# A change to a kernel

A Trainium2 kernel in Tile. Each change is traced through the code before it is run; then its result is given, and at the end why.

## The inputs

From the reference program:

~~~python
D_MODEL = 1024
BATCH = 1
SEQ = 256
DEPTH = 2
CHUNK = 64
N_A_LAYERS = DEPTH // 2
N_B_LAYERS = DEPTH - N_A_LAYERS
GMLP_BLOCK = 128
GMLP_WIDTH = D_MODEL
GMLP_GROUPS = 8
GMLP_GROUP_DIM = GMLP_WIDTH // GMLP_GROUPS
N_HEADS = 16
HEAD_DIM = D_MODEL // N_HEADS
LEFT_CHUNKS = 8
BAND = (LEFT_CHUNKS + 1) * CHUNK
PAD = LEFT_CHUNKS * CHUNK
REL_CLIP = 128
REL_SIZE = 2 * REL_CLIP + 1
D_FF = ((8 * D_MODEL // 3 + 127) // 128) * 128
CONV_WIDTH = 3
EPS = 1e-6
NEG_INF = -1e30
PLE_DIM = 256
SB_HEADS = 8
SB_HEAD_DIM = 64
SB_WIDTH = SB_HEADS * SB_HEAD_DIM
RW_HEADS = 8
RW_HEAD_DIM = 64
RW_WIDTH = RW_HEADS * RW_HEAD_DIM
RW_DECAY_LORA = 64
RW_AAA_LORA = 64
RW_GATE_LORA = 160
RW_GN_EPS = 64e-5
RW_IN = 3 * RW_WIDTH + RW_DECAY_LORA + RW_AAA_LORA + RW_GATE_LORA
HYB_IN = 3 * SB_WIDTH + RW_IN
HYB_OUT = SB_WIDTH + RW_WIDTH
MLA_HEADS = 16
MLA_NOPE = 64
MLA_ROPE = 32
MLA_V = 64
MLA_Q_RANK = 384
MLA_KV_RANK = 256
MLA_DOWN = MLA_Q_RANK + MLA_KV_RANK + MLA_ROPE
def setup_inputs(seed=0):
    out = dict(first_inputs(seed))
    for name, value in second_inputs(seed + 1).items():
        if name != "x":
            out[name + "_2"] = value
    return out
def setup_inputs(seed=0):
    import zlib
    import numpy as np
    out = dict(_drawn_inputs(seed))
    spreads = {}
    factors = {'a_v_norm_g': 5.007,
     'a_b_s': 7.592,
     'kv_norm_g': 8.0,
     'b_norm_g': 8.0,
     'f_conv_b': 5.26,
     'ffn_conv_b_2': 8.0,
     'ple_gate_norm_2': 5.866,
     'rw_a0_2': 4.227,
     'rw_k_k_2': 2.999,
     'rw_ln_w_2': 3.168,
     'rw_ln_b_2': 8.0,
     'mla_q_norm_2': 8.0,
     'mla_kv_norm_2': 5.198}
    for name, (base, spread) in spreads.items():
        noise = np.random.default_rng([zlib.crc32(name.encode()), seed]).standard_normal(out[name].shape)
        drawn = base * np.exp(spread * noise) if base else spread * noise
        out[name] = __import__('jax').numpy.asarray(drawn.astype(out[name].dtype))
    for name, factor in factors.items():
        out[name] = (out[name] * factor).astype(out[name].dtype)
    return out
~~~

## The kernel

This version passes the check below. Parts that the changes do not touch are left out, as marked.

~~~python
import math
from collections import deque
from contextlib import ExitStack, contextmanager
import numpy as np
import concourse.bass as bass
import concourse.tile as tile
from concourse import mybir
F32 = mybir.dt.float32
F32R = mybir.dt.float32r
I32 = mybir.dt.int32
AF = mybir.ActivationFunctionType
ALU = mybir.AluOpType
AX = mybir.AxisListType
PSUM = bass.MemoryType.PSUM
P = 128
S = 256
D = 1024
KD = D // P
FF = 2816
KF = FF // P
CT = 8
LOOK = 2
NEG = -1e30
EPS = 1e-6
# ... lines 25 to 45 left out
NVEC = _n
def _shape_consts():
# ... lines 48 to 77 left out
    cols = np.zeros((P, 8), f)
    cols[:, 0] = inv[i % 16]
    for e, (c0, s0) in enumerate(((64, 96), (32, 0))):
        ph, a, one = np.zeros(P), np.zeros(P), np.ones(P)
# ... lines 82 to 84 left out
        one[c0:c0 + 32] = 0.0
        one[s0:s0 + 32] = 0.0
        cols[:, 1 + 3 * e], cols[:, 2 + 3 * e], cols[:, 3 + 3 * e] = ph, a, one
    c["rope"] = cols
    return c
CONSTS = _shape_consts()
CGROUP = {
    "c0": ["ident", "ones", "hones"],
    "c1": ["sbmask", "anti", "bones", "sel", "reset", "gmask", "amask", "eye64", "lev4", "lev5"],
# ... lines 94 to 107 stand in the diff
        self.nchunks = nchunks
        self.spec = []
        self.chunks = {}
        self.n = 0
        pool = lambda name, bufs, **k: ctx.enter_context(tc.tile_pool(name=name, bufs=bufs, **k))
        self.cp = pool("cp", 1)
        self.hp = pool("hp", 1)
        self.raw = pool("raw", 4)
# ... lines 116 to 121 stand in the diff
        self.pst = pool("pst", 2, space=PSUM)
        self.pso = pool("pso", 1, space=PSUM)
        self.turn = 0
        self.cst = {}
        self.drp = pool("drp", 1, space=bass.MemoryType.DRAM)
# ... lines 127 to 129 left out
    def t(self, pool, shape, tag, dt=F32, **k):
        return pool.tile(shape, dt, tag=tag, name=self.uid(tag), **k)
    def pg(self, shape=(P, 512)):
        return self.t(self.psg, list(shape), "g")
    def ps(self, shape):
        return self.t(self.pss, list(shape), "s")
    def pt(self, shape):
        return self.t(self.pst, list(shape), "t")
    def po(self, shape):
        return self.t(self.pso, list(shape), "o")
    def pa(self, shape=(P, 512)):
        self.turn ^= 1
        return (self.ps if self.turn else self.pt)(shape)
    def mm(self, out, lhsT, rhs, start=True, stop=True):
        self.nc.tensor.matmul(out, lhsT=lhsT, rhs=rhs, start=start, stop=stop, skip_group_check=True)
    def load_consts(self, pool, group):
# ... lines 146 to 149 left out
        for n in CGROUP[group]:
            k = CONSTS[n].shape[1]
            self.cst[n] = ct[:, o:o + k]
            o += k
    def col(self, name, idx=(0,), j=0):
        o = VOFF[name, idx] + j
        return self.vec[:, o:o + 1]
    def cols(self, name, idx=(0,), n=KD):
        o = VOFF[name, idx]
        return self.vec[:, o:o + n]
    def _chunk(self, c):
        if c in self.chunks or c >= self.nchunks:
            return
        nc = self.nc
        raw = self.t(self.raw, [P, CT * P], "raw")
# ... lines 165 to 171 stand in the diff
            nc.vector.tensor_tensor(lo[:, sl], raw[:, sl], hi[:, sl].bitcast(F32), ALU.subtract)
        self.chunks[c] = (hi, lo)
    def w(self, name, idx, k0, cols, n=1):
        i = len(self.spec)
        c, o = divmod(i, CT)
        assert o + n <= CT
        for k in range(c, c + 1 + LOOK):
            self._chunk(k)
        for k in range(n):
            self.spec.append((name, idx, k0, cols(k) if callable(cols) else cols))
        hi, lo = self.chunks[c]
        return hi[:, o * P:(o + n) * P], lo[:, o * P:(o + n) * P]
    def gemm_tile(self, X, ps, name, idx, cols, first=True, k0=0):
        n = len(X)
        for k, (xh, xl) in enumerate(X):
            wh, wl = self.w(name, idx, k0 + k * P, cols)
            self.mm(ps, wh, xh, start=first and k == 0, stop=False)
            self.mm(ps, wh, xl, start=False, stop=False)
            self.mm(ps, wl, xh, start=False, stop=k == n - 1)
    def gemm_rows(self, X, ps2, name, idx, c0, ks=None):
        n = len(X)
        for k in range(*(ks or (0, n))):
            xh, xl = X[k]
            wh, wl = self.w(name, idx, k * P, lambda j: ((c0 + j * P, P),), 4)
            for t in range(2):
                ts = slice(t * P, t * P + P)
                self.mm(ps2[t], xh[:, ts], wh, start=k == 0, stop=False)
# ... lines 199 to 220 stand in the diff
        self.nc.scalar.activation(xh, src, AF.Copy)
        self.nc.vector.tensor_tensor(xl, src, xh.bitcast(F32), ALU.subtract)
        return xh, xl
    def newton(self, x, n, out=None):
        v, sp = self.nc.vector, self.sp
        i = self.t(sp, [P, n], f"nwi{n}", I32)
        j = self.t(sp, [P, n], f"nwj{n}", I32)
        v.tensor_scalar(i, x.bitcast(I32), 1, None, ALU.logical_shift_right)
        v.tensor_scalar(j, i, -1.0, MAGIC, ALU.mult, ALU.add)
        y = j.bitcast(F32)
        a = self.t(sp, [P, n], f"nwa{n}")
        b = self.t(sp, [P, n], f"nwb{n}")
        ys = [self.t(sp, [P, n], f"nwy{n}_{k}") for k in range(3)]
        if out is not None:
            ys[2] = out
        for k in range(3):
            v.scalar_tensor_tensor(a, y, -0.5, y, ALU.mult, ALU.mult)
            v.tensor_tensor(b, a, x, ALU.mult)
            v.scalar_tensor_tensor(ys[k], b, 1.5, y, ALU.add, ALU.mult)
# ... lines 240 to 262 stand in the diff
        dg = self.t(sp, [P, 2, P], "dg")
        for t in range(2):
            nc.vector.tensor_scalar(dg[:, t], self.cst["ident"], rT[:, t:t + 1], None, ALU.mult)
        ps = self.pa([P, S])
        self.mm(ps, self.cst["ones"], dg.rearrange("p a b -> p (a b)"))
        rb = self.t(sp, [P, S], "rb", bufs=4)
        nc.scalar.copy(rb, ps)
        return rb
    def add_h(self, i, ps):
        self.nc.vector.tensor_tensor(self.h[i], ps, self.h[i], ALU.add)
    def proj_residual(self, X, name, idx):
        for i in range(KD):
            ps = self.pg([P, S])
            self.gemm_tile(X, ps, name, idx, ((i * P, P),))
# ... lines 277 to 299 stand in the diff
                ps2 = [self.pg() for _ in range(2)]
                self.gemm_rows(X, ps2, "a_w_in", (0,), D + hf * 512)
                for t in range(2):
                    o = vt[t][:, hf * 512:hf * 512 + 512]
                    a.activation(o, ps2[t], AF.Gelu_apprx_tanh, scale=rT[:, t:t + 1])
                    sq = self.t(p, [P, 512], "vsq")
                    a.activation(sq, o, AF.Square, accum_out=ss[:, hf, t:t + 1])
            x = self.t(p, [P, 2], "vms")
            x2 = self.t(p, [P, 2], "vms2")
            v.tensor_tensor(x, ss[:, 0], ss[:, 1], ALU.add)
            v.tensor_scalar(x2, x, 1.0 / D, EPS, ALU.mult, ALU.add)
            rv = self.newton(x2, 2)
# ... lines 312 to 316 left out
            def gate(g):
                ps = self.pa([P, 2, P])
                for n in range(2):
                    self.mm(ps[:, n], vt[n][:, g * P:g * P + P], ws[:, g])
                s1 = self.t(p, [P, 2, P], "gs1")
                for n in range(2):
                    v.scalar_tensor_tensor(s1[:, n], ps[:, n], self.col("a_v_norm_g", (0,), g), bs[:, g], ALU.mult, ALU.add)
                s2 = self.t(p, [P, S], "gs2")
                v.tensor_tensor(s2, s1.rearrange("p a b -> p (a b)"), us[g], ALU.mult)
                G.append(self.split_plain(s2))
            us = []
            for i in range(KD):
                ps = self.pg([P, S])
                self.gemm_tile(X, ps, "a_w_in", (0,), ((i * P, P),))
                u0 = self.t(p, [P, S], "u0")
                v.tensor_tensor(u0, ps, rb, ALU.mult)
                u = self.t(p, [P, S], "u", bufs=8)
                a.activation(u, u0, AF.Gelu_apprx_tanh)
                us.append(u)
                if i >= 4:
                    gate(2 * (i - 4))
                    gate(2 * (i - 4) + 1)
            self.proj_residual(G, "a_w_out", (0,))
# ... lines 340 to 355 stand in the diff
                ps = self.pg([P, S])
                self.gemm_tile(Xk, ps, "w_kv", (), ((i * P, P),))
                k = self.t(p, [P, S], "k", bufs=3)
                v.tensor_tensor(k, ps, rb, ALU.mult)
                ps = self.pg([P, S])
                self.gemm_tile(Xq, ps, "b_w_q", (0,), ((i * P, P),))
                q = self.t(p, [P, S], "q", bufs=3)
                v.scalar_tensor_tensor(q, ps, 0.125, rb, ALU.mult, ALU.mult)
# ... lines 364 to 368 left out
                W = [self.softmax_head(p, q[r], k[r], bias[:, 2 * (i % 2) + e])
                     for e, r in enumerate((slice(0, 64), slice(64, 128)))]
                self.pv_heads(p, W, [[x[:, i * P + 64 * e:i * P + 64 * e + 64] for x in vv] for e in range(2)],
                              O, (0, 1, 2), "wt", 4)
            self.proj_residual(O, "b_w_o", (0,))
    def softmax_head(self, p, q, k, bias):
        nc = self.nc
        v, a = nc.vector, nc.scalar
        ps = self.ps([P, 384])
# ... lines 378 to 383 left out
        parts = (slice(0, 128), slice(128, 384))
        for i, c in enumerate(parts):
            v.tensor_tensor_reduce(s[:, c], ps[:, c], bias[:, c], -1.0, 3e38, ALU.add, ALU.min, m[:, i:i + 1])
        for i, c in enumerate(parts):
            a.activation(e[:, c], s[:, c], AF.Exp, bias=m[:, i:i + 1], scale=-1.0, accum_out=l[:, i:i + 1])
        rl = self.t(p, [P, 2], "rl", bufs=4)
        v.reciprocal(rl, l)
        pn = self.t(p, [P, 384], "pn", bufs=4)
# ... lines 392 to 398 stand in the diff
            pt = self.pt([P, 384])
            for b, s in enumerate(order):
                nc.tensor.transpose(pt[:, b * P:b * P + P], w[:, s * P:s * P + P], self.cst["ident"])
            wt = self.t(p, [P, 384], tag, bufs=bufs)
            nc.scalar.copy(wt, pt)
            wts.append(wt)
        po = self.po([P, S])
        for b in range(2):
            for e in range(2):
                r = slice(64 * e, 64 * e + 64)
                if b == 0:
# ... lines 410 to 422 stand in the diff
            H = []
            for i in range(KF):
                ps = self.pg([P, 2, S])
                for j in range(2):
                    self.gemm_tile(X, ps[:, j], "f_w_in", (l,), (((j * KF + i) * P, P),), first=j == 0)
                pad = pads[i % 3]
                v.tensor_tensor(pad[:, :, 2:], ps, rb.unsqueeze(1).to_broadcast([P, 2, S]), ALU.mult)
                cc = []
                for j in range(2):
                    cw = lambda k: self.col("f_conv_w", (l, k), j * KF + i)
                    c0 = self.t(p, [P, S], "c0", bufs=3)
                    a.activation(c0, pad[:, j, 2:], AF.Identity, bias=self.col("f_conv_b", (l,), j * KF + i), scale=cw(2))
                    c1 = self.t(p, [P, S], "c1", bufs=3)
                    v.scalar_tensor_tensor(c1, pad[:, j, 1:S + 1], cw(1), c0, ALU.mult, ALU.add)
                    c2 = self.t(p, [P, S], "c2", bufs=4)
                    v.scalar_tensor_tensor(c2, pad[:, j, 0:S], cw(0), c1, ALU.mult, ALU.add)
                    cc.append(c2)
                sg = self.t(p, [P, S], "sg")
                a.activation(sg, cc[1], AF.Silu)
                H.append(self.hidden(p, sg, cc[0]))
            self.proj_residual(H, "f_w_down", (l,))
    def hidden(self, p, x, y):
        pr = self.t(p, [P, S], "pr", bufs=3)
        self.nc.vector.tensor_tensor(pr, x, y, ALU.mult)
        hh = self.t(p, [P, S], "hh", F32R, bufs=KF)
        hl = self.t(p, [P, S], "hl", F32R, bufs=KF)
# ... lines 449 to 473 stand in the diff
            H = []
            for i in range(KF):
                ps = self.pg([P, 2, S])
                for j in range(2):
                    self.gemm_tile(X, ps[:, j], "ffn_w_in_2", (l,), (((j * KF + i) * P, P),), first=j == 0)
                pad = pads[i % 3]
                v.tensor_tensor(pad[:, :, 2:], ps, rb.unsqueeze(1).to_broadcast([P, 2, S]), ALU.mult)
                cw = lambda k: self.col("ffn_conv_w_2", (l, k), i)
                c0 = self.t(p, [P, S], "c0", bufs=3)
                a.activation(c0, pad[:, 1, 2:], AF.Identity, bias=self.col("ffn_conv_b_2", (l,), i), scale=cw(2))
                c1 = self.t(p, [P, S], "c1", bufs=3)
                v.scalar_tensor_tensor(c1, pad[:, 1, 1:S + 1], cw(1), c0, ALU.mult, ALU.add)
                c2 = self.t(p, [P, S], "c2", bufs=3)
                v.scalar_tensor_tensor(c2, pad[:, 1, 0:S], cw(0), c1, ALU.mult, ALU.add)
# ... lines 488 to 498 stand in the diff
        for i in range(KD):
            ps = self.pg([P, S])
            self.gemm_tile(X, ps, "ple_w_proj_2", (l,), ((i * P, P),))
            e = self.t(p, [P, S], "ple_e", bufs=KD)
            a.copy(e, ps)
            E.append(e)
        rT, rb = self.stats(E, D)
        rh = self.t(p, [P, S], "ple_rh")
        v.tensor_scalar(rh, rb, 0.5, None, ALU.mult)
        for i in range(KD):
            v.scalar_tensor_tensor(E[i], E[i], self.col("ple_norm_2", (l,), i), rh, ALU.mult, ALU.mult)
        return E
# ... lines 511 to 518 stand in the diff
            z = self.t(p, [P, S], "ple_z")
            v.tensor_tensor(z, ps, rb, ALU.mult)
            th = self.t(p, [P, S], "ple_t")
            a.activation(th, z, AF.Tanh, scale=0.5)
# ... lines 523 to 535 stand in the diff
        one = lambda name, *sh: self.t(p, list(sh), name, bufs=1)
        c64 = lambda x: x.rearrange("p (c t) -> p c t", t=64)
        half = lambda e: slice(64 * e, 64 * e + 64)
        lora, g2a = b2(512), b2(512)
        g2b = self.t(p, [32, 512], "b2", bufs=NB2)
        for x, n in ((lora, "lora"), (g2a, "g2a"), (g2b, "g2b")):
            a.dma_start(out=x, in_=d[n])
        hw0, ha0, hka, omk = (one(n, P, 4) for n in ("hw0", "ha0", "hka", "omk"))
        v.tensor_scalar(hw0, self.cols("rw_w0_2", n=4), 0.5, None, ALU.mult)
# ... lines 545 to 553 stand in the diff
            g.memset(x[:, 129:130], 1.0)
        E = one("E", P, 4, 4, 65)
        g.memset(E[:, :, :, 0:1], 1.0)
# ... lines 557 to 559 left out
        for i, x in enumerate((dY, dZ)):
# ... lines 561 to 563 left out
        SV = one("SV", P, 4, 4, 2, 64)
        RW0 = 1536
# ... lines 566 to 594 stand in the diff
            v.tensor_scalar(s, s, 0.5, 0.5, ALU.mult, ALU.add)
            R["gl"][i] = s
        def lora_(j):
            js = slice(j * P, j * P + P)
            ps = self.pa([P, S])
            self.mm(ps, lora[0:64, js], R["tw"])
            th = tm()
            a.activation(th, ps, AF.Tanh, scale=0.5, bias=hw0[:, j:j + 1])
            lw = tm()
            v.tensor_scalar(lw, th, -0.5 * CDEC, -0.5 * CDEC, ALU.mult, ALU.add)
            L = tm()
            v.tensor_tensor_scan(L, cst["reset"], lw, 0.0, ALU.mult, ALU.add)
            a.activation(E[:, j, :, 1:65], c64(L), AF.Exp)
            en = f1()
            a.activation(en, L, AF.Exp, scale=-1.0)
            R["ENL"][j] = en
            ps = self.pa([P, S])
            self.mm(ps, lora[64:128, js], R["wal"][64:128])
            ta = f1()
            a.activation(ta, ps, AF.Tanh, scale=0.5, bias=ha0[:, j:j + 1])
            R["TA"][j] = ta
        def kn(j):
            if j == 0:
                R["psn"] = self.po([P, 2, 8])
            sq = tm()
# ... lines 620 to 622 left out
        def knf():
# ... lines 624 to 626 left out
        def prep(j):
# ... lines 628 to 647 left out
        def gp(j):
# ... lines 649 to 651 left out
            for e in range(2):
                ps = self.pa([P, 4, P])
# ... lines 654 to 657 left out
                r2 = half(1 - e)
                v.tensor_tensor(gb[r2], ps[r2, :, 0:64], gm(0)[r2], ALU.mult)
                R["GR"][j, e] = gr
            R["GB"][j] = gb
        bc8 = lambda m: cst[m].unsqueeze(1).to_broadcast([P, 8, 64])
        def am(q):
            ps = self.pa([P, 8, 64])
# ... lines 665 to 671 left out
                (nc.sync, a)[e].dma_start(out=dA[:, e, 8 * q:8 * q + 8], in_=na[half(e)])
            R["MA"][q] = b2(8, 64)
# ... lines 674 to 680 stand in the diff
                (nc.sync, a)[tb % 2].dma_start(out=IA[tb * 32:tb * 32 + 32], in_=blk(dA, tb))
            tf = tp.rearrange("p t s -> p (t s)")
            for t in range(1, 16):
                x = tf[:, 0:t * t].rearrange("p (c s) -> p c s", c=t)
                v.tensor_tensor(x, IA[:, t, 0:t].unsqueeze(1).to_broadcast([P, t, t]),
                                T[:, 0:t, 0:t].rearrange("p s c -> p c s"), ALU.mult)
                v.tensor_reduce(T[:, t, 0:t], x, AX.X, ALU.add)
            v.tensor_copy(TT, T.rearrange("p t s -> p s t"))
            for tb in range(4):
                nc.sync.dma_start(out=blk(dY, tb), in_=T[tb * 32:tb * 32 + 32])
                a.dma_start(out=blk(dZ, tb), in_=TT[tb * 32:tb * 32 + 32])
# ... lines 692 to 696 left out
        def pairs(lhs, rhs):
            ps = self.pa([P, 8, 64])
# ... lines 699 to 705 left out
            v.tensor_tensor(R["W"][q], ps, bc8(f"lev{l}"), ALU.mult)
# ... lines 707 to 715 left out
        def val(j):
# ... lines 717 to 739 left out
        def bv(q):
# ... lines 741 to 748 left out
        def bt(e, i):
# ... lines 750 to 776 left out
        def cs_(c):
# ... lines 778 to 781 left out
            s1 = tm(P, 4, 64)
# ... lines 783 to 801 left out
        def gn(j):
            y = R["y"][j // 2][:, j % 2]
            ps = self.pa([P, S])
            self.mm(ps, cst["bones"], y)
            yc = f1()
            v.scalar_tensor_tensor(yc, ps, -1.0 / 64, y, ALU.mult, ALU.add)
            R["YC"][j] = yc
        def gv(j):
            if j == 0:
                R["psv"] = self.po([P, 2, 8])
            sq = tm()
            a.activation(sq, R["YC"][j], AF.Square)
            for t in range(2):
                self.mm(R["psv"][:, t, 2 * j:2 * j + 2], sq[:, t * P:t * P + P], cst["hones"])
        def gvf():
            x = self.t(p, [P, 16], "kn")
            v.tensor_scalar(x, R["psv"].rearrange("p a b -> p (a b)"), 1.0 / 64, 64e-5, ALU.mult, ALU.add)
            R["rv"] = self.rows(p, self.newton(x, 16))
        def ob(j):
            ps = self.pa([P, S])
            self.mm(ps, cst["sel"][0:8, j * P:j * P + P], R["rv"])
            yn = tm()
            v.tensor_tensor(yn, ps, R["YC"][j], ALU.mult)
            y2 = tm()
# ... lines 826 to 832 stand in the diff
            q = f1()
            v.scalar_tensor_tensor(q, ps, 0.125, rb, ALU.mult, ALU.mult)
            R["qa"][j] = q
        def kv(o, k):
            if k == 0:
                R["ps2"] = [self.pg() for _ in range(2)]
                self.align(4)
            self.gemm_rows(X, R["ps2"], "hyb_w_in_2", (0,), 512 + 512 * o, (k, k + 1))
            if k == KD - 1:
                R["kv"][o] = []
                for t in range(2):
                    x = b2(512)
                    a.activation(x, R["ps2"][t], AF.Copy, scale=rT[:, t:t + 1])
                    R["kv"][o].append(x)
        def jk(j):
            ps = self.pa([P, S])
            for t in range(2):
                self.mm(ps[:, (1 - t) * P:(2 - t) * P], R["kv"][0][t][:, j * P:j * P + P], cst["anti"])
            x = f1()
# ... lines 852 to 859 left out
        def sz(j, e):
            ps = self.ps([P, 384])
            self.mm(ps[:, 0:128], R["qa"][j][half(e), 0:P], R["kr"][j][half(e), P:S])
            self.mm(ps[:, 128:384], R["qa"][j][half(e), P:S], R["kr"][j][half(e)])
            th = st()
            a.activation(th, ps, AF.Tanh, scale=0.5)
            sg = st()
            v.scalar_tensor_tensor(sg, th, 1.0, cst["sbmask"], ALU.add, ALU.mult)
            b = st()
            v.tensor_scalar(b, sg, -1.0, 1.0, ALU.mult, ALU.add)
# ... lines 870 to 872 left out
            w = st()
            v.tensor_tensor(w[:, 0:128], sg[:, 0:128], ex[:, 0:128], ALU.mult)
            v.tensor_tensor(w[:, 128:384], sg[:, 128:384], ex[:, 129:385], ALU.mult)
            R["ST"][j, e] = w
        OA = []
# ... lines 878 to 884 stand in the diff
                name, *args = step.split(".")
                env[name](*(int(x) for x in args))
        self.proj_residual(OA + [R["OB"][j] for j in range(4)], "hyb_w_out_2", (0,))
    def rows(self, p, r):
        ps = self.pa([8, S])
        for t in range(2):
            self.nc.tensor.transpose(ps[:, t * P:t * P + P], r[:, t * 8:t * 8 + 8], self.cst["ident"])
        o = self.t(p, [8, S], "rows", bufs=1)
        self.nc.scalar.copy(o, ps)
        return o
# ... lines 895 to 901 stand in the diff
        pi = self.t(p, [P, S], "pos", I32, bufs=1)
        a.dma_start(out=pi, in_=d["pos"].partition_broadcast(P))
        pf = self.t(p, [P, S], "posf", bufs=1)
        v.tensor_copy(pf, pi)
        rc = cst["rope"]
# ... lines 907 to 918 left out
        for ci, cc in enumerate((C1, C2, C3)):
            r1 = self.t(p, [P, S], f"red{ci}", bufs=1)
            v.scalar_tensor_tensor(r1, kf2, -cc, r0, ALU.mult, ALU.add)
            r0 = r1
        tabs = []
        for e in range(2):
            x = self.t(p, [P, S], "rx0")
            v.tensor_scalar(x, r0, rc[:, 1 + 3 * e:2 + 3 * e], None, ALU.add)
            for cmp, sg in ((ALU.is_gt, -1.0), (ALU.is_lt, 1.0)):
# ... lines 928 to 930 left out
                v.tensor_tensor(x2, x, m, ALU.add)
# ... lines 932 to 934 left out
            s = self.t(p, [P, S], "rx3")
            a.activation(s, y, AF.Sin)
# ... lines 937 to 958 stand in the diff
        self.mm(psk, cst["kmap"][0:64], km)
        krot = self.t(p, [P, S], "krot", bufs=1)
        a.copy(krot, psk)
        tq = []
        for e in range(2):
            t = self.t(p, [P, S], f"tq{e}", bufs=1)
            v.scalar_tensor_tensor(t, tabs[e], 1.0 / math.sqrt(96.0), rqb, ALU.mult, ALU.mult)
            tq.append(t)
        vv = [self.t(p, [P, D], "vv") for _ in range(2)]
        self.align(4)
        for hf in range(2):
            ps2 = [self.pg() for _ in range(2)]
            n = len(Xkv)
            for k, (xh, xl) in enumerate(Xkv):
                wh, wl = self.w("mla_w_ukv_2", (0,), k * P,
                                lambda j: tuple(((8 * hf + 2 * j + u) * P + 64, 64) for u in range(2)), 4)
                for t in range(2):
                    ts = slice(t * P, t * P + P)
                    self.mm(ps2[t], xh[:, ts], wh, start=k == 0, stop=False)
                    self.mm(ps2[t], xl[:, ts], wh, start=False, stop=False)
# ... lines 979 to 981 left out
        O = []
        for i in range(KD):
# ... lines 984 to 986 left out
            for e in range(2):
                r = slice(64 * e, 64 * e + 64)
                r2 = slice(64 - 64 * e, 128 - 64 * e)
# ... lines 990 to 993 left out
            W = []
            for e in range(2):
# ... lines 996 to 1002 left out
                W.append(self.softmax_head(p, q, kh[e], cst["causal"]))
            self.pv_heads(p, W, [[x[:, i * P + 64 * e:i * P + 64 * e + 64] for x in vv] for e in range(2)],
                          O, (0, 1, 2), "wt", 4)
        self.proj_residual(O, "mla_w_o_2", (0,))
    def finish(self):
        nc = self.nc
        with self.phase("finish", 1) as p:
            rT, rb = self.stats(self.h, D)
            for i in range(KD):
                o = self.t(p, [P, S], "out", bufs=4)
                nc.vector.scalar_tensor_tensor(o, self.h[i], self.col("final_norm_2", (), i), rb, ALU.mult, ALU.mult)
                nc.sync.dma_start(out=self.d["out"][i], in_=o)
    def run(self, stages=("gmlp", "f0", "att", "f1", "hyb", "g0", "mla", "g1")):
        self.begin()
        if "gmlp" in stages:
            self.gmlp()
        if "f0" in stages:
            self.ffn1(0)
        if "att" in stages:
            self.attention_block1()
# ... lines 1023 to 1041 stand in the diff
        else:
            self.finish()
def pack_weights(inputs, spec, nchunks):
    wall = np.zeros((nchunks, P, CT, P), np.float32)
    for i, (name, idx, k0, pieces) in enumerate(spec):
        if name is None:
# ... lines 1048 to 1051 left out
        c, o = divmod(i, CT)
        at = 0
        for c0, n in pieces:
# ... lines 1055 to 1057 left out
    return wall.reshape(nchunks, P, CT * P)
def pack_inputs(inputs):
# ... lines 1060 to 1062 left out
    vec = np.zeros((P, NVEC), f)
# ... lines 1064 to 1078 left out
    of = inputs["b_rel_bias"][0][:, np.clip(q + P - k, -128, 128) + 128]
# ... lines 1080 to 1088 left out
def build(nc, inputs, stages=None, nchunks=NCH):
# ... lines 1090 to 1095 left out
    with tile.TileContext(nc) as tc:
        with ExitStack() as ctx:
            net = Net(ctx, tc, d, nchunks)
# ... lines 1099 to 1111 left out
~~~

## The check

Each version is built for the chip and then run in the instruction-level simulator with its race detector on. The run must end, and the outputs must be finite and agree with the reference within bounds. A version can fail by a data race, a semaphore race, a deadlock, NaN or inf, wrong values, a read of memory that it has not written, or a refusal by the build. The simulator fills memory that was never written with NaN and refuses most reads of bytes that still belong to an earlier tile. Tile gives a tile its slot at its first write; tiles of one tag take their slots in the order in which the code first writes them, while other ready work may be reordered; a deadlock over slots is found when the kernel is built.

## Change 1, to the kernel above

~~~diff
--- before.py
+++ after.py
@@ -94,14 +94,36 @@
     "c2": ["causal", "kmap", "rope"],
 }
 HYB_ORDER = """
-kx.0 kx.1 kx.2 kx.3 wal kn.0 kn.1 kn.2 kn.3 rx.0 lora_.0 rx.1 lora_.1 rx.2 knf lora_.2 rx.3 lora_.3
-prep.0 vx.0 prep.1 qa.0 vx.1 prep.2 qa.1 vx.2 prep.3 gp.0 qa.2 gp.1 am.0 qa.3 gp.2 vx.3 gp.3 am.1 inv16
-kv.0.0 val.0 kv.0.1 val.1 kv.0.2 val.2 kv.0.3 val.3 kv.0.4 bv.0 kv.0.5 bv.1 kv.0.6 kv.0.7 bt.0.0 bt.1.0 gl.0 bt.0.1 bt.1.1 gl.1 jk.0 jk.1 jk.2 jk.3
+kx.0 kx.1 wal kn.0 kn.1 kn.2 kn.3 rx.0 lora_.0 lora_.1 knf hu rx.1 lora_.2 lora_.3
+prep.0 prep.1 vx.0 qa.0 prep.2 qa.1 prep.3 gp.0 qa.2 gp.1 am.0 qa.3 gp.2 vx.1 gp.3 am.1 inv16
+kv.0.0 val.0 kv.0.1 val.1 kv.0.2 val.2 kv.0.3 val.3 kv.0.4 bv.0 kv.0.5 bv.1 kv.0.6 kv.0.7 bt.0.0 bt.1.0 gl bt.0.1 bt.1.1 jk.0 jk.1 jk.2 jk.3
 kv.1.0 sz.0.0 kv.1.1 sz.0.1 kv.1.2 kv.1.3 gt.0 kv.1.4 gt.1 kv.1.5 gt.2 kv.1.6 gt.3 kv.1.7 jv.0 jv.1
 sz.1.0 lw_.4.0 sz.1.1 lw_.4.1 ly.0 ly.1 lz.0 lz.1 sp.0 lw_.5.0 sp.1 lw_.5.1 sz.2.0 lz.0 lz.1
 ck.0 sz.2.1 ct.0 cs_.0 cy.0 ck.1 sz.3.0 ct.1 cs_.1 sp.2 cy.1 ck.2 sz.3.1 ct.2 cs_.2 cy.2 ck.3 sp.3 ct.3 cy.3
 gn.0 gn.1 gn.2 gn.3 gv.0 gv.1 gv.2 gv.3 gvf ob.0 ob.1 ob.2 ob.3
 """
+class Sums:
+    def __init__(self, net, tag="sqa"):
+        self.net, self.tag, self.acc = net, tag, None
+    def add(self, h, scale=1.0):
+        net = self.net
+        sq = net.t(net.sp, [P, S], "sq")
+        net.nc.scalar.activation(sq, h, AF.Square, scale=scale)
+        if self.acc is not None:
+            a2 = net.t(net.sp, [P, S], self.tag)
+            net.nc.vector.tensor_tensor(a2, self.acc, sq, ALU.add)
+            sq = a2
+        self.acc = sq
+    def total(self, ps):
+        for t in range(2):
+            self.net.mm(ps[:, t:t + 1], self.acc[:, t * P:t * P + P], self.net.cst["ones"][:, 0:1])
+    def mean(self, dim):
+        net = self.net
+        ps = net.pa([P, 2])
+        self.total(ps)
+        x = net.t(net.sp, [P, 2], "msq")
+        net.nc.vector.tensor_scalar(x, ps, 1.0 / dim, EPS, ALU.mult, ALU.add)
+        return x
 class Net:
     def __init__(self, ctx, tc, d, nchunks):
         self.ctx, self.tc, self.nc, self.d = ctx, tc, tc.nc, d
@@ -116,6 +138,7 @@
         self.whp = pool("whp", 3)
         self.wlp = pool("wlp", 3)
         self.sp = pool("sp", 2)
+        self.xp = pool("xp", KD)
         self.side = 0
         self.psg = pool("psg", 3, space=PSUM)
         self.pss = pool("pss", 2, space=PSUM)
@@ -165,7 +188,7 @@
         nc.sync.dma_start(out=raw, in_=self.d["wall"][c])
         hi = self.t(self.whp, [P, CT * P], "whi", F32R)
         lo = self.t(self.wlp, [P, CT * P], "wlo", F32R)
-        q = 512
+        q = CT * P
         for s in range(CT * P // q):
             sl = slice(s * q, s * q + q)
             nc.scalar.activation(hi[:, sl], raw[:, sl], AF.Copy)
@@ -199,22 +222,27 @@
                 self.mm(ps2[t], xl[:, ts], wh, start=False, stop=False)
                 self.mm(ps2[t], xh[:, ts], wl, start=False, stop=k == n - 1)
     @contextmanager
-    def phase(self, name, xbufs):
+    def phase(self, name, xbufs=1):
         self.side ^= 1
         with self.tc.tile_pool(name=name, bufs=2, side="right" if self.side else "left", reuse_waits="tile") as p:
             self.p, self.xbufs = p, xbufs
             yield p
-    def xtile(self):
-        return (self.t(self.p, [P, S], "xh", F32R, bufs=self.xbufs),
-                self.t(self.p, [P, S], "xl", F32R, bufs=self.xbufs))
-    def split(self, tiles, gains):
-        nc, X = self.nc, []
-        for i, h in enumerate(tiles):
-            xh, xl = self.xtile()
-            nc.scalar.activation(xh, h, AF.Copy, scale=gains[:, i:i + 1])
-            nc.vector.scalar_tensor_tensor(xl, h, gains[:, i:i + 1], xh.bitcast(F32), ALU.mult, ALU.subtract)
-            X.append((xh, xl))
-        return X
+    def xtile(self, own=True):
+        if own:
+            return [self.t(self.p, [P, S], n, F32R, bufs=self.xbufs) for n in ("xh", "xl")]
+        return [self.t(self.xp, [P, S], n, F32R) for n in ("xh", "xl")]
+    def split(self, h, gain, own=True):
+        xh, xl = self.xtile(own)
+        self.nc.scalar.activation(xh, h, AF.Copy, scale=gain)
+        self.nc.vector.scalar_tensor_tensor(xl, h, gain, xh.bitcast(F32), ALU.mult, ALU.subtract)
+        return xh, xl
+    def enter(self, gains):
+        sums, X = Sums(self), []
+        for i, h in enumerate(self.h):
+            X.append(self.split(h, gains[:, i:i + 1], False))
+            sums.add(h)
+        rT = self.newton(sums.mean(D), 2)
+        return X, rT, self.bcast(rT)
     def split_plain(self, src, xh=None, xl=None):
         if xh is None:
             xh, xl = self.xtile()
@@ -240,23 +268,10 @@
             y = ys[k]
         return y
     def stats(self, tiles, dim):
-        nc, sp = self.nc, self.sp
-        acc = None
+        sums = Sums(self)
         for h in tiles:
-            sq = self.t(sp, [P, S], "sq", bufs=3)
-            nc.scalar.activation(sq, h, AF.Square)
-            if acc is None:
-                acc = sq
-            else:
-                a2 = self.t(sp, [P, S], "sqa")
-                nc.vector.tensor_tensor(a2, acc, sq, ALU.add)
-                acc = a2
-        ps = self.pa([P, 2])
-        for t in range(2):
-            self.mm(ps[:, t:t + 1], acc[:, t * P:t * P + P], self.cst["ones"][:, 0:1])
-        x = self.t(sp, [P, 2], "msq")
-        nc.vector.tensor_scalar(x, ps, 1.0 / dim, EPS, ALU.mult, ALU.add)
-        rT = self.newton(x, 2)
+            sums.add(h)
+        rT = self.newton(sums.mean(dim), 2)
         return rT, self.bcast(rT)
     def bcast(self, rT):
         nc, sp = self.nc, self.sp
@@ -277,23 +292,23 @@
             self.add_h(i, ps)
     def begin(self):
         nc, d = self.nc, self.d
+        self._chunk(0)
+        self.vec = self.t(self.cp, [P, NVEC], "vec")
+        nc.scalar.dma_start(out=self.vec, in_=d["vec"])
         self.h = [self.t(self.hp, [P, S], f"h{i}") for i in range(KD)]
         for i in range(KD):
-            nc.scalar.dma_start(out=self.h[i], in_=d["x"][i])
-        self.vec = self.t(self.cp, [P, NVEC], "vec")
-        nc.scalar.dma_start(out=self.vec, in_=d["vec"])
+            (nc.scalar, nc.sync)[i % 2].dma_start(out=self.h[i], in_=d["x"][i])
         self.load_consts(self.cp, "c0")
     def gmlp(self):
         nc, d = self.nc, self.d
         v, a = nc.vector, nc.scalar
-        with self.phase("gmlp", 16) as p:
+        X, rT, rb = self.enter(self.cols("a_norm_g"))
+        with self.phase("gmlp", 8) as p:
             ws = self.t(p, [P, 8, P], "ws", bufs=1)
             a.dma_start(out=ws, in_=d["ws"])
             bs = self.t(p, [P, 8, P], "bs", bufs=1)
             a.dma_start(out=bs, in_=d["bs"].partition_broadcast(P))
             v.memset(ws[64:128, :, 0:64], 0.0)
-            X = self.split(self.h, self.cols("a_norm_g"))
-            rT, rb = self.stats(self.h, D)
             vt = [self.t(p, [P, D], "vt") for _ in range(2)]
             ss = self.t(p, [P, 2, 2], "ss")
             for hf in range(2):
@@ -340,16 +355,16 @@
     def attention_block1(self):
         nc, d = self.nc, self.d
         v, a = nc.vector, nc.scalar
-        with self.phase("att1", 24) as p:
-            Xk = self.split(self.h, self.cols("kv_norm_g", ()))
-            rT, rb = self.stats(self.h, D)
+        Xk, rT, rb = self.enter(self.cols("kv_norm_g", ()))
+        with self.phase("att1", 16) as p:
             vv = [self.t(p, [P, D], "vv") for _ in range(2)]
             for hf in range(2):
                 ps2 = [self.pg() for _ in range(2)]
                 self.gemm_rows(Xk, ps2, "w_kv", (), D + hf * 512)
                 for t in range(2):
                     a.activation(vv[t][:, hf * 512:hf * 512 + 512], ps2[t], AF.Copy, scale=rT[:, t:t + 1])
-            Xq = self.split(self.h, self.cols("b_norm_g"))
+            bg = self.cols("b_norm_g")
+            Xq = [self.split(h, bg[:, i:i + 1]) for i, h in enumerate(self.h)]
             O = []
             bias = None
             for i in range(KD):
@@ -392,7 +407,7 @@
         v.tensor_scalar(pn[:, 0:128], e[:, 0:128], rl[:, 0:1], None, ALU.mult)
         a.activation(pn[:, 128:384], e[:, 128:384], AF.Copy, scale=rl[:, 1:2])
         return pn
-    def pv_heads(self, p, W, vh, O, order, tag, bufs):
+    def pv_heads(self, p, W, vh, O, order, tag, bufs, out=(None, None)):
         nc = self.nc
         wts = []
         for w in W:
@@ -410,13 +425,12 @@
                     self.mm(po[r], vh[e][0], wts[e][:, 0:256], stop=False)
                 else:
                     self.mm(po[r, P:S], vh[e][1], wts[e][:, 256:384], start=False)
-        O.append(self.split_plain(po))
+        O.append(self.split_plain(po, *out))
     def ffn1(self, l):
         nc = self.nc
         v, a = nc.vector, nc.scalar
-        with self.phase(f"ffn1_{l}", 8) as p:
-            X = self.split(self.h, self.cols("f_norm_g", (l,)))
-            rT, rb = self.stats(self.h, D)
+        X, rT, rb = self.enter(self.cols("f_norm_g", (l,)))
+        with self.phase(f"ffn1_{l}") as p:
             pads = [self.t(p, [P, 2, S + 2], f"pad{i}", bufs=1) for i in range(3)]
             for t in pads:
                 nc.gpsimd.memset(t[:, :, 0:2], 0.0)
@@ -449,25 +463,35 @@
         return self.split_plain(pr, hh, hl)
     def between(self):
         nc = self.nc
-        v = nc.vector
-        g = self.t(self.sp, [P, KD], "gg", bufs=1)
-        v.tensor_tensor(g, self.cols("final_norm_g", ()), self.cols("attn_norm_2", (0,)), ALU.mult)
-        X = self.split(self.h, g)
-        r1, rb1 = self.stats(self.h, D)
-        for i in range(KD):
-            v.scalar_tensor_tensor(self.h[i], self.h[i], self.col("final_norm_g", (), i), rb1, ALU.mult, ALU.mult)
-        r2, rb2 = self.stats(self.h, D)
-        r = self.t(self.sp, [P, 2], "r12")
-        rb = self.t(self.sp, [P, S], "rb", bufs=4)
-        v.tensor_tensor(r, r1, r2, ALU.mult)
-        v.tensor_tensor(rb, rb1, rb2, ALU.mult)
-        return X, r, rb
+        v, sp = nc.vector, self.sp
+        gf = self.cols("final_norm_g", ())
+        g = self.t(sp, [P, KD], "gg", bufs=1)
+        v.tensor_tensor(g, gf, self.cols("attn_norm_2", (0,)), ALU.mult)
+        s1, s2, X = Sums(self), Sums(self, "sqb"), []
+        for i, h in enumerate(self.h):
+            X.append(self.split(h, g[:, i:i + 1], False))
+            s1.add(h)
+            s2.add(h, gf[:, i:i + 1])
+        ps = self.pa([P, 4])
+        s1.total(ps[:, 0:2])
+        s2.total(ps[:, 2:4])
+        x = self.t(sp, [P, 4], "msq4", bufs=1)
+        y = self.t(sp, [P, 2], "msq")
+        v.tensor_scalar(x[:, 0:2], ps[:, 0:2], 1.0 / D, EPS, ALU.mult, ALU.add)
+        v.tensor_scalar(y, x[:, 0:2], EPS, None, ALU.mult)
+        v.scalar_tensor_tensor(x[:, 2:4], ps[:, 2:4], 1.0 / D, y, ALU.mult, ALU.add)
+        r = self.newton(x, 4)
+        rb = self.bcast(r[:, 2:4])
+        rb1 = self.bcast(r[:, 0:2])
+        def update():
+            for i in range(KD):
+                v.scalar_tensor_tensor(self.h[i], self.h[i], gf[:, i:i + 1], rb1, ALU.mult, ALU.mult)
+        return X, r[:, 2:4], rb, update
     def ffn2(self, l):
         nc = self.nc
         v, a = nc.vector, nc.scalar
-        with self.phase(f"ffn2_{l}", 8) as p:
-            X = self.split(self.h, self.cols("ffn_norm_2", (l,)))
-            rT, rb = self.stats(self.h, D)
+        X, rT, rb = self.enter(self.cols("ffn_norm_2", (l,)))
+        with self.phase(f"ffn2_{l}", 2) as p:
             pads = [self.t(p, [P, 2, S + 2], f"pad{i}", bufs=1) for i in range(3)]
             for t in pads:
                 nc.gpsimd.memset(t[:, 1, 0:2], 0.0)
@@ -488,11 +512,13 @@
                 ge = self.t(p, [P, S], "sg")
                 a.activation(ge, c2, AF.Gelu)
                 H.append(self.hidden(p, ge, pad[:, 0, 2:]))
+            E = self.ple_e(l, p)
             self.proj_residual(H, "ffn_w_out_2", (l,))
+            self.ple(l, E, p)
     def ple_e(self, l, p):
         nc = self.nc
         v, a = nc.vector, nc.scalar
-        pt = self.t(p, [P, 2, S], "ple_p")
+        pt = self.t(p, [P, 2, S], "ple_p", bufs=1)
         nc.gpsimd.dma_start(out=pt, in_=self.d["p"][l])
         X = [self.split_plain(pt[:, k]) for k in range(2)]
         E = []
@@ -511,8 +537,7 @@
     def ple(self, l, E, p):
         nc = self.nc
         v, a = nc.vector, nc.scalar
-        X = self.split(self.h, self.cols("ple_gate_norm_2", (l,)))
-        rT, rb = self.stats(self.h, D)
+        X, rT, rb = self.enter(self.cols("ple_gate_norm_2", (l,)))
         for i in range(KD):
             ps = self.pg([P, S])
             self.gemm_tile(X, ps, "ple_w_gate_2", (l,), ((i * P, P),))
@@ -523,13 +548,18 @@
             ge = self.t(p, [P, S], "ple_g")
             v.scalar_tensor_tensor(ge, th, 1.0, E[i], ALU.add, ALU.mult)
             v.tensor_tensor(self.h[i], self.h[i], ge, ALU.add)
-    def hybrid(self, p):
+    def hybrid(self):
         nc, d, cst = self.nc, self.d, self.cst
         v, a, g = nc.vector, nc.scalar, nc.gpsimd
-        X, rT, rb = self.between()
+        X, rT, rb, hu = self.between()
+        with self.phase("hyb") as p:
+            self.hybrid_body(p, X, rT, rb, hu)
+    def hybrid_body(self, p, X, rT, rb, hu):
+        nc, d, cst = self.nc, self.d, self.cst
+        v, a, g = nc.vector, nc.scalar, nc.gpsimd
         self.load_consts(p, "c1")
-        NTM, NST, NB2 = 8, 5, 18
-        f1 = lambda: self.t(p, [P, S], "f1", bufs=20)
+        NTM, NST, NB2 = 10, 5, 18
+        f1 = lambda dt=F32: self.t(p, [P, S], "f1", dt, bufs=20)
         tm = lambda *sh: self.t(p, list(sh) or [P, S], "tm", bufs=NTM)
         b2 = lambda *sh: self.t(p, [P, *sh], "b2", bufs=NB2)
         st = lambda: self.t(p, [P, 384], "st", bufs=NST)
@@ -545,9 +575,9 @@
         v.tensor_scalar(ha0, self.cols("rw_a0_2", n=4), 0.5, None, ALU.mult)
         v.tensor_scalar(hka, self.cols("rw_k_a_2", n=4), 0.5, None, ALU.mult)
         v.tensor_scalar(omk, hka, -1.0, 1.0, ALU.mult, ALU.add)
-        pads = [one(f"rpad{i}", P, S + 1) for i in range(3)]
+        pads = [one(f"rpad{i}", P, 2, S + 1) for i in range(2)]
         for t in pads:
-            g.memset(t[:, 0:1], 0.0)
+            g.memset(t[:, :, 0:1], 0.0)
         EX = [one(f"EX{i}", P, 386) for i in range(2)]
         for x in EX:
             g.memset(x[:, 0:1], 1.0)
@@ -566,29 +596,38 @@
         R = dict(kx={}, rx={}, vx={}, gl={}, qa={}, kv={}, kr={}, vr={}, ENL={}, TA={}, KP={}, KR={}, BK={}, GR={}, GB={},
                  MA={}, Y={}, Y2={}, Z={}, W={}, GT={}, BL={}, BV={}, BT={}, ST={}, YC={}, OB={})
         cnt = [0]
-        def mixed(muj, *pieces):
-            ps = self.pg([P, S])
-            self.gemm_tile(X, ps, "hyb_w_in_2", (0,), pieces)
-            pad = pads[cnt[0] % 3]
+        def mixed(*parts):
+            n = len(parts)
+            ps = self.pg([P, n, S])
+            for i, (muj, pieces) in enumerate(parts):
+                self.gemm_tile(X, ps[:, i], "hyb_w_in_2", (0,), pieces, first=i == 0)
+            pad = pads[cnt[0] % 2]
             cnt[0] += 1
-            v.tensor_tensor(pad[:, 1:], ps, rb, ALU.mult)
-            df = tm()
-            v.tensor_tensor(df, pad[:, 0:S], pad[:, 1:], ALU.subtract)
-            xm = f1()
-            v.scalar_tensor_tensor(xm, df, self.col("rw_mu_2", (0,), muj), pad[:, 1:], ALU.mult, ALU.add)
-            return xm
-        def kx(j):
-            R["kx"][j] = mixed(4 + j, (RW0 + 512 + j * P, P))
-        def rx(j):
-            R["rx"][j] = mixed(j, (RW0 + j * P, P))
-        def vx(j):
-            R["vx"][j] = mixed(8 + j, (RW0 + 1024 + j * P, P))
+            v.tensor_tensor(pad[:, 0:n, 1:], ps, rb.unsqueeze(1).to_broadcast([P, n, S]), ALU.mult)
+            out = []
+            for i, (muj, pieces) in enumerate(parts):
+                df = tm()
+                v.tensor_tensor(df, pad[:, i, 0:S], pad[:, i, 1:], ALU.subtract)
+                xm = f1()
+                v.scalar_tensor_tensor(xm, df, self.col("rw_mu_2", (0,), muj), pad[:, i, 1:], ALU.mult, ALU.add)
+                out.append(xm)
+            return out
+        def cols_(o, j):
+            return (4 * o + j, ((RW0 + 512 * o + j * P, P),))
+        def rx(q):
+            R["rx"][2 * q], R["rx"][2 * q + 1] = mixed(cols_(0, 2 * q), cols_(0, 2 * q + 1))
+        def kx(q):
+            R["kx"][2 * q], R["kx"][2 * q + 1] = mixed(cols_(1, 2 * q), cols_(1, 2 * q + 1))
+        def vx(q):
+            R["vx"][2 * q], R["vx"][2 * q + 1] = mixed(cols_(2, 2 * q), cols_(2, 2 * q + 1))
         def wal():
-            R["wal"] = mixed(12, (RW0 + 1536, P))
+            R["wal"], x = mixed((12, ((RW0 + 1536, P),)), (13, ((RW0 + 1664, P),)))
             R["tw"] = tm(64, S)
             a.activation(R["tw"], R["wal"][0:64], AF.Tanh)
-        def gl(i):
-            x = mixed(13 + i, *(((RW0 + 1792, 32), (-1, 96)) if i else ((RW0 + 1664, P),)))
+            gates(0, x)
+        def gl():
+            gates(1, *mixed((14, ((RW0 + 1792, 32), (-1, 96)))))
+        def gates(i, x):
             n = 32 if i else P
             s = one(f"sg{i}", n, S)
             a.activation(s, x[0:n], AF.Tanh, scale=0.5)
@@ -674,7 +713,7 @@
             g.tensor_tensor(R["MA"][q], na, bc8("eye64"), ALU.add)
         def inv16():
             blk = lambda x, tb: x[tb * 16:tb * 16 + 16, :, :, tb * 16:tb * 16 + 16].rearrange("t e j s -> (e j) t s")
-            IA, T, TT, tp = (one(n, P, 16, 16) for n in ("IA", "T16", "TT16", "tp16"))
+            IA, T, TT, tp = (tm(P, 16, 16) for _ in range(4))
             g.memset(T, 0.0)
             g.memset(T.rearrange("p t s -> p (t s)")[:, 0:256:17], 1.0)
             for tb in range(4):
@@ -826,7 +865,7 @@
             v.scalar_tensor_tensor(y2, yn, self.col("rw_ln_w_2", (0,), j), R["BL"][j], ALU.mult, ALU.add)
             o = tm()
             v.tensor_tensor(o, y2, R["GT"][j], ALU.mult)
-            R["OB"][j] = self.split_plain(o)
+            R["OB"][j] = self.split_plain(o, f1(F32R), f1(F32R))
         def qa(j):
             ps = self.pg([P, S])
             self.gemm_tile(X, ps, "hyb_w_in_2", (0,), ((j * P, P),))
@@ -878,7 +917,7 @@
         def sp(j):
             self.pv_heads(p, [R["ST"][j, e] for e in range(2)],
                           [[R["vr"][t][:, j * P + 64 * e:j * P + 64 * e + 64] for t in (1, 0)] for e in range(2)],
-                          OA, (0, 2, 1), "st", NST)
+                          OA, (0, 2, 1), "st", NST, (f1(F32R), f1(F32R)))
         env = dict(locals())
         with self.tc.manual_schedule(engines={mybir.EngineType.PE}):
             for step in HYB_ORDER.split():
@@ -895,7 +934,11 @@
     def align(self, n):
         while len(self.spec) % n:
             self.w(None, None, 0, ())
-    def mla(self, p):
+    def mla(self):
+        X, rT, rb = self.enter(self.cols("attn_norm_2", (1,)))
+        with self.phase("mla", 13) as p:
+            self.mla_body(p, X, rb)
+    def mla_body(self, p, X, rb):
         nc, d, cst = self.nc, self.d, self.cst
         v, a, g = nc.vector, nc.scalar, nc.gpsimd
         self.load_consts(p, "c2")
@@ -937,22 +980,24 @@
             t = self.t(p, [P, S], f"tab{e}", bufs=1)
             v.tensor_scalar(t, s, rc[:, 2 + 3 * e:3 + 3 * e], rc[:, 3 + 3 * e:4 + 3 * e], ALU.mult, ALU.add)
             tabs.append(t)
-        X = self.split(self.h, self.cols("attn_norm_2", (1,)))
-        rT, rb = self.stats(self.h, D)
         swap = lambda c: ((c + 16, 16), (c, 16))
-        def down(pieces, tag):
-            ps = self.pg([P, S])
-            self.gemm_tile(X, ps, "mla_w_down_2", (0,), pieces)
-            c = self.t(p, [P, S], tag, bufs=1)
-            v.tensor_tensor(c, ps, rb, ALU.mult)
-            return c
-        ckv = [down(((384 + j * P, P),), f"ckv{j}") for j in range(2)]
-        cq = [down(((j * P, P),), f"cq{j}") for j in range(3)]
-        kro = down(swap(640) + ((640, 32), (-1, 64)), "kro")
-        Xkv = self.split(ckv, self.cols("mla_kv_norm_2", n=2))
-        rkT, rkb = self.stats(ckv, 256)
-        Xq = self.split(cq, self.cols("mla_q_norm_2", n=3))
-        rqT, rqb = self.stats(cq, 384)
+        def down(tag, *parts):
+            ps = self.pg([P, 2, S])
+            for i, pieces in enumerate(parts):
+                self.gemm_tile(X, ps[:, i], "mla_w_down_2", (0,), pieces, first=i == 0)
+            c = self.t(p, [P, 2, S], tag, bufs=1)
+            v.tensor_tensor(c, ps, rb.unsqueeze(1).to_broadcast([P, 2, S]), ALU.mult)
+            return c[:, 0], c[:, 1]
+        def latent(c, gain):
+            gs = self.cols(gain, n=len(c))
+            out = [self.split(x, gs[:, i:i + 1]) for i, x in enumerate(c)]
+            rT, rb = self.stats(c, P * len(c))
+            return out, rT, rb
+        ckv = down("ckv", *(((384 + j * P, P),) for j in range(2)))
+        cq = down("cq", *(((j * P, P),) for j in range(2)))
+        cq2, kro = down("ckr", ((2 * P, P),), swap(640) + ((640, 32), (-1, 64)))
+        Xkv, rkT, rkb = latent(ckv, "mla_kv_norm_2")
+        Xq, rqT, rqb = latent((*cq, cq2), "mla_q_norm_2")
         km = self.t(p, [64, S], "km", bufs=1)
         v.tensor_tensor(km, kro[0:64], tabs[1][0:64], ALU.mult)
         psk = self.pa([P, S])
@@ -1023,19 +1068,13 @@
         if "f1" in stages:
             self.ffn1(1)
         if "hyb" in stages:
-            with self.phase("hyb", 8) as p:
-                self.hybrid(p)
+            self.hybrid()
         if "g0" in stages:
             self.ffn2(0)
-            with self.phase("ple0", 10) as p:
-                self.ple(0, self.ple_e(0, p), p)
         if "mla" in stages:
-            with self.phase("mla", 16) as p:
-                self.mla(p)
+            self.mla()
         if "g1" in stages:
             self.ffn2(1)
-            with self.phase("ple1", 10) as p:
-                self.ple(1, self.ple_e(1, p), p)
         if "raw" in stages:
             for i in range(KD):
                 self.nc.sync.dma_start(out=self.d["out"][i], in_=self.h[i])
~~~

### Trace

1. The hunks, in order.
- HYB_ORDER: the calls kx, rx, vx now come in pairs; `hu` is a step; `gl` loses its index.
- New class `Sums`: pool `sp`, tags "sq", "sqa" or "sqb", "msq"; PSUM through `pa`.
- New pool `xp` with `KD` = 8 buffers, tags "xh" and "xl".
- `_chunk`: `q` goes from 512 to 1024.
- `xtile`, `split` and `stats` are rewritten and `enter` is added; "sq" loses `bufs=3`.
- `begin`: DMA order and queues change.
- gmlp, attention, ffn1, ffn2: `enter` comes before the phase; phase buffer counts shrink.
- `pv_heads`: optional output tiles.
- `between`: two `Sums` in one loop, a joint `newton` of width 4, a deferred `update`.
- ffn2 and ple share one phase; ple_e moves before the output projection.
- hybrid: split into a body, two-wide pads, NTM 8 to 10, inv16 buffers on "tm", outputs on "f1".
- mla: paired `down` with bank-wide PSUM tiles, `latent`, phase buffers 13.
- `run`: the calls follow.

2. HYB_ORDER names. `env = dict(locals())` sits in `hybrid_body`, whose parameter list holds `hu`, so the step finds `update`. `gl()` takes no argument, and `R["gl"][0]` is set from `wal` through `gates(0, x)`, `[1]` from `gl`. Both precede gt.0. kn.0 to kn.3 follow kx.1, which writes `R["kx"][2]` and `[3]`; lora_.0 follows wal, which writes `R["tw"]`. The names close.

3. `_chunk`: with q = 1024 the loop `range(CT * P // q)` runs once over `[0:1024]`, the whole of hi and lo. Nothing is left unwritten.

4. Weight order. The spec is recorded in call order, so a reordered step carries its own tiles. Do four-wide requests still fit `o + n <= CT`? The hybrid gemm calls of `mixed` take 8 each, 15 column tiles before and 6·2 + 2 + 1 = 15 now; ple_e takes 2·8 = 16, the ffn2 output 22·8 = 176. All are multiples of 8, so `o` stays 0 or 4 in the row gemms, and the chunk count does not move.

5. Paired PSUM. `ps = self.pg([P, n, S])` with n = 2 is 2·256·4 = 2048 bytes, one bank. Part 0 runs with start at k = 0; part 1 has `first=i == 0` false. The Trainium skill's page on PSUM says that a `first_mm` matmul clears the bits of the whole bank, and that a later matmul where the bit is clear overwrites. Part 0 sets only its own 256 columns, and it is complete before part 1 begins, so part 1 overwrites at k = 0 and adds after. `down` has the same shape. Sound.

6. `Sums.add` with one instance. `sp` is `pool("sp", 2)`, and `net.t(net.sp, [P, S], "sq")` gives no bufs, so "sq" has two slots. Is two enough, when three stood there? In `enter`: h0 writes sq#0, kept as acc. h1 writes sq#1; a2#0 = sq#0 + sq#1 frees both. h2 writes sq#2 and a2#1 = a2#0 + sq#2, which frees a2#0 and sq#2. The last trip, h7, is like h2. At most two of each are live, so `enter` and `stats` run.

7. `between`, with two instances. `s1, s2, X = Sums(self), Sums(self, "sqb"), []`: the second argument changes `self.tag`, which names only a2. The line `sq = net.t(net.sp, [P, S], "sq")` uses the literal tag for both. By hand:
- h0, `s1.add(h)`: sq#0 takes slot 0; `self.acc` is None, so s1.acc = sq#0.
- h0, `s2.add(h, ...)`: sq#1 takes slot 1; s2.acc = sq#1.
- h1, `s1.add(h)`: the Square writes sq#2, which needs a slot.

Who frees one? The only reader of sq#0 is `tensor_tensor(a2, self.acc, sq, ALU.add)` of s1 on h1, with inputs sq#0 and sq#2. It cannot run until sq#2 is written. The only reader of sq#1 is s2's add on h1, with inputs sq#1 and sq#3; sq#3 is first written after sq#2 in the same tag's order, and needs a slot itself. So sq#2 waits on a release that waits on sq#2, or on sq#3 behind it.

8. Can something break that cycle? Reordering cannot: tiles of one tag are first written in code order, and both holders have a later reader that depends on a tile with no slot. The separate "sqb" tag relieves only a2. Tiles of "sq" from the ffn1 before it are released and give no third slot. The printed `sp` pool has 2 buffers, and the only printed `bufs=3` on "sq" is the removed line. The cycle holds on every schedule; a slot cycle is found when the kernel is built.

9. The arithmetic of `between`, for completeness. The second norm is of h·gf·r1, so r1·r2 = rsqrt(m2 + EPS·(m1 + EPS)), where x[:, 0:2] = m1 + EPS and y = EPS·x. The code forms `ps/D + y` and takes r[:, 2:4]. Values would be right. `s2.add` passes a [P, 1] scale to the activation, which ScalarE takes as a pointer operand. The four single-column matmuls each start and none accumulates, so clearing the bank loses no data.

10. `update` scales h by rb1 after the splits and squares have read it; those reads come earlier in the code and Tile orders the overwrite behind them.

11. inv16 on "tm": [P, 16, 16] is 256 floats, like [P, S]. At most three of IA, T, TT and tp are live together, three of ten slots, and `R["tw"]` was last read by lora_.3. The left-out lines also use "tm", so the full count cannot be formed, but no cycle shows in the printed ones.

12. "xh" and "xl" counts: att1 holds Xq 8 + O 8 = 16; mla 2 + 3 + 8 = 13; gmlp 8; ple_e 2. Each equals its phase's number. In hybrid the outputs move to "f1": 4·2 + 4·2 = 16 of 20 slots beside YC's four; whether left-out users hold more at that point is not shown.

13. Space: `xp` adds 16 KiB per partition, while hyb and the ffn phases each drop 14 KiB or so of "xh" and "xl". The full total rests on left-out allocations and cannot be formed.

14. Weighing. The certain fault is step 7: three "sq" tiles must live at once over two slots, on any schedule that includes `between`. The "f1" count of step 12 would be the same kind of failure and only possible. The forecast is that the build reports a deadlock over the slots of "sq" in `between`.

Verdict before the run: it deadlocks (chance of passing: 4 in 100).

### Result

The version deadlocked.

~~~text
DeadlockException: Deadlock detected!
Tile sq1594_7728 (needed by I-7729, InstActivation from kernel.py::111) is waiting for a slot of tag 'sq' of pool 'sp' (bufs=2); all of that tag's slots are held by sq1590_7720, sq1591_7722.
Tile whi1713_8158 (needed by I-8160, InstActivation from kernel.py::194) is waiting for a slot of tag 'whi' of pool 'whp' (bufs=3); all of that tag's slots are held by whi1692_8036, whi1695_8066, whi1710_8128.
Tile raw1788_8427 (needed by I-8428, InstDMACopy from kernel.py::188) is waiting for a slot of tag 'raw' of pool 'raw' (bufs=4); all of that tag's slots are held by raw1712_8156, raw1744_8259, raw1747_8289, raw1785_8397.
If the tiles on a line above must be live at the same time, raise bufs= for their tag or give some of them another tag.
  line 1147, in kernel: arrays = build(nc, inputs)
  line 1135, in build: with tile.TileContext(nc) as tc:
~~~

## Trying a fix

Step 7 found this fault. sq1590_7720 and sq1591_7722 are the first squares of s1 and s2 on h0, and they hold both slots of tag "sq" in pool sp. sq1594_7728 is s1's square on h1, which both releases wait for. The whi and raw lines likely follow from the stalled matmuls of the hybrid.

~~~diff
--- before.py
+++ after.py
@@ -108,5 +108,5 @@
     def add(self, h, scale=1.0):
         net = self.net
-        sq = net.t(net.sp, [P, S], "sq")
+        sq = net.t(net.sp, [P, S], self.tag if self.acc is None else "sq")
         net.nc.scalar.activation(sq, h, AF.Square, scale=scale)
         if self.acc is not None:
~~~

The first square of each instance now takes its own tag, "sqa" or "sqb". Tag "sq" then holds only squares that the next add releases, and each accumulator tag needs two tiles at once, which its two slots give. No buffer is added, so the space total stays. The remaining risk is a fault hidden so far: the counts of "tm" and "f1" in the hybrid rest partly on left-out lines. A pass is more likely than not. Chance of passing: 80 in 100.

The patched version passed the check.

The run confirms that the cycle over tag "sq" is gone and that no second fault was behind it for the check; the patched version was not run on a chip. The patch cures the fault for the check. It gives up neither an overlap nor a part of the change: both sums still run in one loop of `between`. The try's "tm" and "f1" worry, resting partly on left-out lines, did not come true.

## Why change 1 failed

The rule that decides the case, from the code and the message, is that two slots cannot serve three tiles that must be live together. A first square kept as `self.acc` stays live until the next `add` of its own instance.

Before the change, `stats` ran one sum at a time, with `bufs=3` on "sq", so two sums never shared the tag in one loop.

On a chip. The build stops while the instructions are being ordered, so no program exists and nothing reaches a chip.

The trace in hindsight. Step 7 decided it, and step 8 rightly rules out reordering.

Step 13 is false in "the ffn phases each drop 14 KiB or so". A "xh" and "xl" pair takes 2 KiB per partition. ffn2 goes from 8 pairs to 2, a drop of 12 KiB, and its phase also takes in the ple tiles. ffn1 no longer draws the pair at all, a drop of 16 KiB. In the printed lines hyb draws none either, since its X comes from `xp` and its outputs from "f1", so it too drops 16 KiB.

Steps 11, 12 and 13 left counts open because of left-out lines. The patched version keeps those parts unchanged and passed, so the "f1" and "tm" doubts and the space doubt are settled for the check.

To carry over. When two running accumulations that were sequential are interleaved in one loop, count the live tiles of every tag they share, including a first tile that is kept as the accumulator. A separate tag for the later sums does not cover that first tile.
